# A change to a kernel

A Trainium2 kernel in raw Bass. Each change is traced through the code before it is run; then its result is given, and at the end why.

## The inputs

From the reference program:

~~~python
D_MODEL = 1024
BATCH = 1
SEQ = 256
DEPTH = 2
PLE_DIM = 256
N_EVEN = (DEPTH + 1) // 2
N_ODD = DEPTH // 2
DA_HEADS = 4
DA_HEAD_DIM = 64
DA_V_DIM = 2 * DA_HEAD_DIM
DA_QK_WIDTH = DA_HEADS * 2 * DA_HEAD_DIM
DA_WIDTH = DA_HEADS * DA_V_DIM
ROPE_THETA = 500000.0
ROT_DIM = DA_HEAD_DIM // 4
Q_BLOCK = 128
SC_WIDTH = 512
SC_WIDTH_CONV = 3
EVEN_IN_WIDTH = 3 * DA_QK_WIDTH // 2 * 2 // 2 * 0 + DA_QK_WIDTH * 2 + DA_WIDTH + 3 * SC_WIDTH
GM_WIDTH = D_MODEL
GM_GROUPS = 8
GM_GROUP_CH = GM_WIDTH // GM_GROUPS
GM_CHUNK = 128
D_FF = 2816
N_EXPERTS = 8
TOP_K = 2
MOE_BLOCK = 256
RMS_EPS = 1e-6
LN_EPS = 1e-5
HEAD_DIM = 64
D_MIX = D_MODEL
N_MIXERS = 4
N_GROUP_HEADS = D_MIX // (N_MIXERS * HEAD_DIM)
QB = 128
NEG = -1e30
TINY = 1e-30
BIG = 1e9
SWA_HEADS = N_GROUP_HEADS
SWA_KV_HEADS = 2
SWA_WINDOW = 128
MLA_HEADS = N_GROUP_HEADS
MLA_Q_RANK = 3 * D_MODEL // 16
MLA_KV_RANK = D_MODEL // 8
MLA_NOPE = 64
MLA_ROPE = 32
MLA_V = 64
ROPE_THETA_2 = 10000.0
NSA_CMP_LEN = 32
def setup_inputs(seed=0):
    out = dict(first_inputs(seed))
    for name, value in second_inputs(seed + 1).items():
        if name != "x":
            out[name + "_2"] = value
    return out
def setup_inputs(seed=0):
    import zlib
    import numpy as np
    out = dict(_drawn_inputs(seed))
    spreads = {}
    factors = {'ln_ple': 3.44,
     'c_ln_b': 4.944,
     'norm_mix_g_2': 8.0,
     'norm_mlp_g_2': 4.542,
     'b_ada_2': 2.674,
     'swa_sinks_2': 28.112,
     'mla_q_norm_g_2': 8.0,
     'mla_kv_norm_g_2': 8.0,
     'nsa_cmp_pos_k_2': 8.0,
     'nsa_cmp_pos_v_2': 31.15,
     'nsa_cmp_k_w1_2': 4.334,
     'nsa_cmp_k_w2_2': 4.198,
     'final_norm_g_2': 8.293}
    for name, (base, spread) in spreads.items():
        noise = np.random.default_rng([zlib.crc32(name.encode()), seed]).standard_normal(out[name].shape)
        drawn = base * np.exp(spread * noise) if base else spread * noise
        out[name] = jnp.asarray(drawn.astype(out[name].dtype))
    for name, factor in factors.items():
        out[name] = (out[name] * factor).astype(out[name].dtype)
    return out
~~~

## The kernel

This version passes the check below. Parts that the changes do not touch are left out, as marked.

~~~python
import math
from contextlib import ExitStack
import numpy as np
import concourse.bass as bass
from concourse import mybir
F32 = mybir.dt.float32
F32R = mybir.dt.float32r
I32 = mybir.dt.int32
U32 = mybir.dt.uint32
ALU = mybir.AluOpType
ACT = mybir.ActivationFunctionType
AX = mybir.AxisListType
P = 128
D = 1024
S = 256
KT = D // P
QB = S // P
BANK = 512
# ... lines 19 to 21 left out
PAIRS = 3
MOE_PAIRS = 4
F1 = 2816
NE = 8
# ... lines 26 to 30 left out
LN_EPS = 1e-5
# ... lines 32 to 54 left out
W_MOE = W_COUT + 4
W_PLE1 = W_MOE + 3 * J1 * NE
W_BLK = W_PLE1 + 5
B_IN, B_V, B_SMALL, B_CMP, B_OUT, B_MLP = 0, 3, 9, 10, 12, 16
B_ALL = B_MLP + 2 * J2
SLOTS = W_BLK + 2 * B_ALL
# ... lines 61 to 88 left out
def buffers_of_halves():
    moe = range(2 * W_MOE, 2 * W_PLE1)
    buffer = [(m - moe.start) % MOE_PAIRS if m in moe else m % PAIRS for m in range(2 * SLOTS)]
    held, before = {}, []
# ... lines 93 to 107 left out
def slots_by_expert():
    out = []
    for e in range(NE):
# ... lines 111 to 117 left out
for _n, _w in [("gain", 80), ("subln", 1), ("conv", 12), ("invf", 1), ("bs", 8), ("router", 64),
               ("iota", 8), ("c", 8), ("bada", 64), ("mlag", 6), ("pos", 64), ("nsac", 2 * NCMP), ("ident", P),
# ... lines 120 to 122 left out
    _at += _w
NCOLS = _at
FIRST_COLS = COLS["cmpw2"][0]
# ... lines 126 to 132 stand in the diff
        return [("diff", qb, hg) for hg in range(2) for qb in range(QB)]
    return [(kind, qb, 0) for kind in ("swa", "moba", "nsas", "nsaw", "mla", "nsac") for qb in range(QB)]
def score_bank(block_layer, g, i):
    return 0 if block_layer is None or i <= TAIL else 2 * (g % 2)
def mix_bank(block_layer, g):
    return 6 + g % 2 if block_layer is None else 6
# ... lines 139 to 145 left out
def build(nc, a, out):
    stream, consts, pos, lam_in, ln_rows, w_s, sinks, bada_rows, fin_row, x_in = (
        a[n] for n in ("stream", "consts", "pos", "lam", "ln_rows", "w_s", "sinks", "bada_rows", "fin_row", "x"))
    with ExitStack() as ctx:
# ... lines 150 to 153 left out
        ps = ctx.enter_context(nc.psum_tensor("ps", [P, 8, BANK], F32))
# ... lines 155 to 161 left out
        resid = sb("resid", [P, QB, D])
        xT = sb("xT", [P, KT, S])
        rows = sb("rows", [P, QB, D])
# ... lines 165 to 169 left out
        stat = sb("stat", [P, 16])
# ... lines 171 to 180 left out
        mv = sb("mv", [P, 2, 2])
# ... lines 182 to 189 left out
        gate = sb("gate", [P, QB, NE + 1])
        most = sb("most", [P, 8])
# ... lines 192 to 198 left out
        ident = col("ident")
# ... lines 200 to 205 left out
        v_rows = arena[:, 2048:4096].rearrange("p (b n) -> p b n", b=QB)
# ... lines 207 to 243 left out
        def bank(b, n=1):
            return ps[:, b:b + n, :].rearrange("p b n -> p (b n)")
# ... lines 246 to 259 left out
        root_asked = sem("root_asked")
        root_ready = sem("root_ready")
        rows_scaled = sem("rows_scaled")
# ... lines 263 to 299 left out
        resid_ready = sem("resid_ready")
        act_ready = sem("act_ready")
        hid_ready = sem("hid_ready")
        ple_gated = sem("ple_gated")
        gelu_done = sem("gelu_done")
# ... lines 305 to 316 left out
        class Pass:
            def __init__(self, name, chunk, landed, hi_ready, lo_ready, done, first_slot):
# ... lines 319 to 333 left out
                self.merged = sem(name + "merged")
# ... lines 335 to 359 left out
        moe = Pass("moe_", 0, landed, hi_ready, lo_ready, half_done, W_MOE)
# ... lines 361 to 364 left out
        def merge_bank(e, t):
            return 0 if (e, t) == (NE - 1, 1) else 6
        def overflowing(eng):
            eng.wait_ge(routed, 1)
            return eng.value_load(most_i[0:1, 0:1], min_val=0, max_val=S) > P
# ... lines 370 to 375 left out
        def _(sp):
            sp.dma_start(resid[:, :, :], x_in.rearrange("(b p) n -> p b n", p=P)).then_inc(resid_in, 16)
# ... lines 378 to 385 left out
            with sp.If(overflowing(sp)):
                sp.wait_ge(lo_ready, 2 * W_PLE1)
# ... lines 388 to 393 left out
            for t in range(QB):
                sp.wait_ge(out_ready, t + 1)
                sp.dma_start(out[t * P:(t + 1) * P, :], rows[:, t, :]).then_inc(out_done, 16)
            sp.wait_ge(out_done, 16 * QB)
        @block.tensor
        def _(pe):
# ... lines 400 to 410 left out
                              start=True, stop=True)
            def rowsT(k):
# ... lines 413 to 421 stand in the diff
                for f in range(4):
                    turn(0, f)
                scaled(2)
                for f in range(KT):
                    if f == 4:
                        for late in range(4, KT):
                            turn(0, late)
                        scaled(3)
                    last = turn(1, f)
                    if f % 2:
                        last.then_inc(rowsT_ready, 1)
                if k != 4:
                    unsplit[0] = KT * NORM_AT[k]
            def x_tile(k):
                if unsplit[0] is not None:
# ... lines 437 to 675 left out
            def ple(layer, n0):
                row_product(n0, 0)
                pe.wait_ge(ple_split, layer + 1)
# ... lines 679 to 684 left out
            pe.wait_ge(ple_gated, 4)
# ... lines 686 to 771 left out
            def moe_turn(s):
                pe.wait_ge(moe.hid_ready, s + 1)
# ... lines 774 to 776 left out
                last.then_inc(moe.hidT_ready, 1)
            def moe_down(s):
                e, j = s // J1, s % J1
                pe.wait_ge(moe.hidT_lo, s + 1)
# ... lines 781 to 789 left out
            def moe_scatter(e, t):
                if t == 0:
                    pe.wait_ge(moe.selT_kept, e + 1)
                    pe.wait_ge(y_split, 2 * e + 2)
                    if e >= 1:
                        pe.wait_ge(moe.merged, 2 * e)
                elif e < NE - 1:
                    pe.wait_ge(moe.merged, 2 * e + 1)
                for h in range(2):
                    c = slice(h * BANK, (h + 1) * BANK)
                    pick = pickT[:, t * P:(t + 1) * P]
                    pe.matmul(ps[:, merge_bank(e, t) + h, :], pick, y_hi[:, c], start=True, stop=False)
                    last = pe.matmul(ps[:, merge_bank(e, t) + h, :], pick, y_lo[:, c], start=False, stop=True)
                last.then_inc(moe.scattered, 1)
            def moe_step(s):
                e, j = s // J1, s % J1
                n, c0 = up_slot(s), P * (e % 2)
                if j == 0:
                    pe.wait_ge(moe.gathered_lo, 2 * e + 2)
                if s >= 2:
                    pe.wait_ge(moe.hid_ready, s - 1)
# ... lines 811 to 816 left out
                if j == 5:
                    for t in range(QB):
                        last = pe.transpose(ps[:, 3, t * P:(t + 1) * P], sel[:, t, :], ident)
                    last.then_inc(moe.selT_ready, 1)
                if j == 7 and e + 1 < NE:
                    pe.wait_ge(moe.merged, 2 * e)
# ... lines 823 to 832 left out
            def expert(w, turn_, x):
# ... lines 834 to 863 left out
                for j in range(J1 + 1):
                    if j < J1:
                        up(n, j % 2, 0)
                    if j == 1:
                        pe.wait_ge(w.merged, e(1, 1))
# ... lines 869 to 883 left out
                for t in range(QB):
                    for h in range(2):
                        last = pe.matmul(ps[:, (4, 2)[t] + h, :], selT[:, t, :], y_rows[:, h * BANK:(h + 1) * BANK],
                                         start=True, stop=True)
                    last.then_inc(w.scattered, 1)
            gather(moe, 1)
            for s in range(STEPS):
# ... lines 891 to 900 stand in the diff
                n0 = W_BLK + l * B_ALL
                if l == 0:
                    pe.wait_ge(ple_gated, 8)
# ... lines 904 to 1037 left out
        def _(dve):
            steps = [0]
            def link(ins):
                steps[0] += 1
                ins.then_inc(dve_step, 1)
                dve.wait_ge(dve_step, steps[0])
            split_at, split_end = [0], [2 * W_PLE1]
# ... lines 1045 to 1062 left out
            def split_to(m_end):
                for m in range(split_at[0], min(m_end, split_end[0])):
                    if m % 2 == 0:
                        for slot in ada_before(m // 2):
                            fold(slot)
                    dve.wait_ge(hi_ready, m + 1)
                    a = m % 2 * HALF
                    hi, lo = half_buffer(m)
                    q = PLACE["work", m // 2]
                    dve.tensor_tensor(lo, ring[:, q % RING, a:a + HALF], hi.bitcast(F32), ALU.subtract)\
                        .then_inc(lo_ready, 1)
                    split_at[0] = m + 1
# ... lines 1075 to 1081 left out
            def root(src, n, scale, eps):
                dve.tensor_scalar(stat[:, 0:n], src, scale, eps, ALU.mult, ALU.add).then_inc(root_asked, 1)
                roots[0] += 1
                dve.wait_ge(root_ready, roots[0])
            norms = [0]
            def sum_of_squares(k, n):
                dve.wait_ge(squared, sum(SQUARES[:k]) + n)
            def ask_root(k, t):
                if k == 6:
                    sum_of_squares(6, 2 * t + 2)
                    m, q = stat[:, 2 * t:2 * t + 1], stat[:, 2 * t + 1:2 * t + 2]
                    dve.tensor_scalar(m, stat[:, 8 + 2 * t:9 + 2 * t], 1.0 / D, RMS_EPS, ALU.mult, ALU.add)
                    link(dve.tensor_scalar(q, stat[:, 9 + 2 * t:10 + 2 * t], 1.0 / D, None, ALU.mult))
                    ins = dve.scalar_tensor_tensor(out=q, in0=m, scalar=RMS_EPS, in1=q, op0=ALU.mult, op1=ALU.add)
                elif t == 0:
                    if SQUARES[k] == 2:
                        link(dve.tensor_tensor_reduce(out=rows[:, 0, :], in0=resid[:, 0, :], in1=resid[:, 0, :],
                                                      scale=1.0, scalar=0.0, op0=ALU.mult, op1=ALU.add,
                                                      accum_out=stat[:, 8:9]))
                    else:
                        sum_of_squares(k, 1)
                    ins = dve.tensor_scalar(stat[:, 0:1], stat[:, 8:9], 1.0 / D, RMS_EPS, ALU.mult, ALU.add)
                else:
                    sum_of_squares(k, SQUARES[k] - 1)
                    link(dve.tensor_scalar(stat[:, 1:2], stat[:, 9:10], 1.0 / D, RMS_EPS, ALU.mult, ALU.add))
                    sum_of_squares(k, SQUARES[k])
                    ins = dve.scalar_tensor_tensor(out=stat[:, 1:2], in0=stat[:, 10:11], scalar=1.0 / D,
                                                   in1=stat[:, 1:2], op0=ALU.mult, op1=ALU.add)
                ins.then_inc(root_asked, 1)
                roots[0] += 1
                asked[t] = roots[0]
            asked = [0, 0]
            def scale(k, t):
                dve.wait_ge(root_ready, asked[t])
                if k == 10:
                    dve.scalar_tensor_tensor(out=rows[:, t, :], in0=resid[:, t, :], scalar=stat[:, t:t + 1],
                                             in1=ln_g, op0=ALU.mult, op1=ALU.mult).then_inc(out_ready, 1)
                else:
                    r = stat[:, 2 * t + 1:2 * t + 2] if k == 6 else stat[:, t:t + 1]
                    src, dst = (rows, resid) if k == 6 else (resid, rows)
                    if k == 4:
                        dve.wait_ge(moe_gain_in, 16)
                        for c in (slice(0, BANK), slice(BANK, D)):
                            ins = dve.scalar_tensor_tensor(out=rows[:, t, c], in0=resid[:, t, c], scalar=r,
                                                           in1=moe_gain[:, c], op0=ALU.mult, op1=ALU.mult)
                            if (t, c.start) != (0, 0):
                                ins.then_inc(rows_scaled, 1)
                        return
# ... lines 1130 to 1142 stand in the diff
                    between()
                if k == 4:
                    for b in range(4):
                        dve.wait_ge(rowsT_ready, 4 * k + b + 1)
                        dve.tensor_copy(xT[:, 2 * b:2 * b + 2, :].rearrange("p f s -> p (f s)"), ps[:, 4 + b, :])\
                            .then_inc(gained, 1)
                    return
                def modulate(f):
                    dve.wait_ge(rowsT_ready, 4 * k + f // 2 + 1)
                    dve.tensor_scalar(xT[:, f, :], ps[:, 4 + f // 2, (f % 2) * S:(f % 2 + 1) * S], gain[:, f:f + 1],
                                      shift[:, f:f + 1], ALU.mult, ALU.add).then_inc(gained, 1)
                turns = {0: (0, 1), 2: (4,), 3: (5,)} if shift is not None else {}
                for f in range(KT):
                    for ahead_ in turns.get(f, ()):
                        modulate(ahead_)
                    dve.wait_ge(normed_hi, KT * NORM_AT[k] + (f + 1 if shift is not None else f // 2 * 2 + 2))
                    hi = x_hi[:, f, :].bitcast(F32)
                    if shift is not None:
                        if f in OWN_TILES:
                            dve.wait_ge(gained, GAINED_AT[k] + OWN_TILES.index(f) + 1)
                        else:
                            dve.wait_ge(modulated, 4 * (k - 6) + ACT_TILES.index(f) + 1)
                        ins = dve.tensor_tensor(x_lo[:, f, :], xT[:, f, :], hi, ALU.subtract)
                    else:
                        ins = dve.scalar_tensor_tensor(out=x_lo[:, f, :], in0=ps[:, 4 + f // 2, (f % 2) * S:(f % 2 + 1) * S],
                                                       scalar=gain[:, f:f + 1], in1=hi, op0=ALU.mult, op1=ALU.subtract)
                    ins.then_inc(normed, 1)
            def gain(k):
                return col("gain", 8 * k, 8)
            branches = [0]
            def add_branch(k, end, gate=None, first_half=0):
                split_to(2 * end)
                branches[0] += 1
                for t in range(QB):
# ... lines 1177 to 1180 left out
                    src = bank(4 + 2 * t, 2)
                    if gate is not None:
                        link(dve.tensor_tensor(rows[:, t, :], src, gate, ALU.mult))
                        src = rows[:, t, :]
                    soon = gate is None or first_half
                    if t == 0:
# ... lines 1187 to 1200 stand in the diff
                def soften(i):
                    kind, qb, hg = groups[i]
                    g = base + i
                    kw = NCMP if kind == "nsac" else P * (qb + 1)
                    src = bank(score_bank(layer, g, i), 2).rearrange("p (u k) -> p u k", u=4)[:, :, 0:kw]
                    sc = score[:, g % 2, :, 0:kw]
                    m = soft[:, g % 4, 0, :]
                    scale = 96.0 ** -0.5 if kind == "mla" else 0.125
# ... lines 1209 to 1226 left out
                    if kind == "nsac":
                        dve.tensor_scalar(m, m, GUARD, -scale, ALU.max, ALU.mult).then_inc(max_ready, 1)
                    else:
                        dve.tensor_scalar(m, m, -scale, None, ALU.mult).then_inc(max_ready, 1)
                def finish(i):
# ... lines 1232 to 1247 left out
                    dst = rows[:, qb, m0:m0 + 256].rearrange("p (u n) -> p u n", u=4)
                    if kind.startswith("nsa"):
                        b = "csw".index(kind[3])
                        if (kind, qb) == ("nsas", 0):
                            dve.wait_ge(gates_ready, layer + 1)
# ... lines 1253 to 1301 left out
            def keep_gated(t):
                for half in range(2):
                    dve.wait_ge(catT_hi, 2 + 2 * t + half + 1)
                    at = slice(None), slice(4 * half, 4 * half + 4), slice(t * P, (t + 1) * P)
                    dve.tensor_tensor(x_lo[at], ps[:, 2 * t + half, :].rearrange("p (f s) -> p f s", f=4),
                                      x_hi[at].bitcast(F32), ALU.subtract).then_inc(catT_kept, 1)
            def keep_cat(count, before, gain=None):
                for n in range(count):
                    dve.wait_ge(catT_hi, before + n + 1)
                    t, h = (n, 0) if count == 2 else (n // 2, n % 2)
                    at = slice(None), slice(4 * h, 4 * h + 4), slice(t * P, (t + 1) * P)
# ... lines 1313 to 1325 left out
            def scale_columns(l, i):
                dve.wait_ge(ada_taken, 2 * l + i + 1)
                dve.scalar_tensor_tensor(out=modg[:, i, :], in0=ada[:, 16 * i + 8:16 * i + 16], scalar=1.0,
                                         in1=gain(6 + 2 * l + i), op0=ALU.add, op1=ALU.mult).then_inc(modg_ready, 1)
# ... lines 1330 to 1428 left out
            dve.tensor_scalar(stat[:, 0:8], stat[:, 8:16], 1.0 / P, RMS_EPS, ALU.mult, ALU.add).then_inc(root_asked, 1)
            roots[0] += 1
            split_to(reach(2 * (W_BCH + 4) + 1))
            dve.wait_ge(root_ready, roots[0])
# ... lines 1433 to 1448 left out
            norm(1, gain(1), next_half=2 * (W_OUT0 + 4) + 2)
            for j in range(J1):
                hidden(j, lambda j: j + 1, W_FFN0 + swiglu_up(j) + 1, True)
            def split_ple(layer):
                split(h_hi[:, 0, :], h_lo[:, 0, :], col("ple", 2 * S * layer, 2 * S)).then_inc(ple_split, 1)
# ... lines 1454 to 1459 stand in the diff
                branches[0] += 1
                for t in range(QB):
# ... lines 1462 to 1465 left out
                    for half in range(2):
                        c = slice(half * BANK, (half + 1) * BANK)
                        dve.wait_ge(ple_gated, 4 * layer + 2 * t + half + 1)
                        link(dve.tensor_tensor(rows[:, t, c], rows[:, t, c], ps[:, 4 + 2 * t + half, :], ALU.mult))
                        ins = dve.tensor_tensor(resid[:, t, c], resid[:, t, c], rows[:, t, c], ALU.add)
                        ins.then_inc(resid_ready, 1)
# ... lines 1472 to 1480 stand in the diff
                take_columns(0, 1)
# ... lines 1482 to 1487 stand in the diff
                dve.wait_ge(gelu_done, 2 * t + 2)
                for half in range(2):
                    ins = dve.bn_stats(bn[:, t, half, :], v_rows[:, t, half * BANK:(half + 1) * BANK])
# ... lines 1491 to 1504 stand in the diff
                dve.tensor_tensor(v_rows[:, t, :], v_rows[:, t, :], ln_b, ALU.add).then_inc(vn_ready, 1)
            split_to(reach(u0 + 5))
            for t in range(QB):
                for half in range(2):
                    dve.wait_ge(gelu_done, 4 + 2 * t + half + 1)
                    dve.wait_ge(spatial_ready, 2 * t + half + 1)
                    for i in range(4):
                        g = 4 * half + i
                        ins = dve.scalar_tensor_tensor(out=rows[:, t, g * P:(g + 1) * P],
# ... lines 1514 to 1550 left out
            dve.memset(most[:, 0:1], 0.0).then_inc(member_ready, 1)
# ... lines 1552 to 1559 left out
            dve.tensor_tensor(place[:, :, 0:NE], place[:, :, 0:NE], member[:, :, :], ALU.add).then_inc(routed, 1)
            dve.wait_ge(routed, 1)
            def select(w, n):
                rank = col("slot", w.chunk * P, P)
                e = slice(n, n + 1) if isinstance(n, int) else bass.ds(n, 1)
                for t in range(QB):
                    pl = place[:, t, e]
                    ins = dve.tensor_scalar(sel[:, t, :], rank, pl, None, ALU.is_equal)
                    if w is second_pass:
                        ins = dve.tensor_scalar(selg[:, t, :], rank, pl, gate[:, t, e], ALU.is_equal, ALU.mult)
# ... lines 1570 to 1576 left out
            def moe_lo(s):
                dve.wait_ge(moe.hidT_hi, s + 1)
                c = 256 * (s % 2)
                dve.tensor_tensor(h_lo[:, s % 2, 0:256], ps[:, 2, c:c + 256], h_hi[:, s % 2, 0:256].bitcast(F32),
# ... lines 1581 to 1588 stand in the diff
                    dve.wait_ge(moe.y_kept, 2 * e + h + 1)
                    dve.tensor_tensor(y_lo[:, c], ps[:, 4 + h, :], y_hi[:, c].bitcast(F32), ALU.subtract)\
                        .then_inc(y_split, 1)
            def moe_step(s):
                e, j = s // J1, s % J1
                n = up_slot(s)
                if s >= 1:
                    if j == 1 and e >= 1:
                        split_to(reach(2 * n + 1))
                        split_y(e - 1)
# ... lines 1599 to 1601 left out
                        split_to(reach(2 * (n + 1)))
                        moe_lo(s - 1)
                split_to(reach(2 * (n + 2)))
# ... lines 1605 to 1611 stand in the diff
                if j == 8 and e + 1 < NE:
                    take(moe, [2 * e + 3, 2 * e + 4], P * ((e + 1) % 2))
            def more_experts(w):
                select(w, 0)
                take(w, [1, 2])
                dve.memset(most[:, 2:3], 0.0).then_inc(w.merged, 1)
                with dve.Fori(0, NE // 2) as turn:
                    at = [0]
                    for x in range(2):
                        expert(w, turn, x, at)
            def expert(w, turn, x, at):
                def e(per, plus):
                    return turn * (2 * per) + (x * per + plus)
                def ahead(halves):
                    for m in range(at[0], min(x * EH + halves + PAIRS, BODY)):
                        dve.wait_ge(w.hi_ready, turn * BODY + (2 * w.first + m + 1))
                        a = m % 2 * HALF
                        dve.tensor_tensor(w_lo[:, m % PAIRS, :], ring[:, m // 2 % RING, a:a + HALF],
                                          w_hi[:, m % PAIRS, :].bitcast(F32), ALU.subtract).then_inc(w.lo_ready, 1)
# ... lines 1631 to 1651 left out
                for t in range(QB):
                    dve.wait_ge(w.scattered, e(2, t + 1))
                    ins = dve.tensor_tensor(resid[:, t, :], resid[:, t, :], bank((4, 2)[t], 2), ALU.add)
                ins.then_inc(w.merged, 1)
                dve.wait_ge(w.merged, e(1, 2))
            select(moe, 0)
            take(moe, [1, 2])
            for s in range(STEPS):
# ... lines 1660 to 1680 stand in the diff
            ple(1, 6, gain_finals)
            for l in range(2):
                n0 = W_BLK + l * B_ALL
                if l == 0:
                    norm(6, modg[:, 0, :], ada[:, 0:8], next_half=2 * n0 + 1)
                    for t in range(QB):
                        dve.wait_ge(finals_gained, t + 1)
                        dve.tensor_scalar(resid[:, t, :], rows[:, t, :], stat[:, 2 * t:2 * t + 1], None, ALU.mult)
                else:
# ... lines 1690 to 1692 left out
                    norm(8, modg[:, 0, :], ada[:, 0:8], next_half=2 * n0 + 1, before=first_columns)
                job0 = 10 + IN_SLOTS * l
                h0 = 2 * n0
                lat, roots_of = scratch[:, 3 * S:5 * S], scratch[:, 6 * S:8 * S]
# ... lines 1697 to 1777 left out
        def _(act):
            steps = [0]
            def link(ins):
                steps[0] += 1
                ins.then_inc(act_step, 1)
                act.wait_ge(act_step, steps[0])
            split_at, split_end = [0], [2 * W_PLE1]
            def split_to(m_end):
                for m in range(split_at[0], min(m_end, split_end[0])):
                    q, a = PLACE["work", m // 2], m % 2 * HALF
                    act.wait_ge(landed[q % RING], 16 * (q // RING + 1))
                    if BEFORE[m] >= 0:
                        act.wait_ge(half_done, BEFORE[m] + 1)
                    act.activation(half_buffer(m)[0], ring[:, q % RING, a:a + HALF], ACT.Copy).then_inc(hi_ready, 1)
                    split_at[0] = m + 1
            def slots_done(n):
                split_to(reach(2 * n))
# ... lines 1795 to 1800 stand in the diff
                if k == 6:
                    for t in range(QB):
                        act.wait_ge(resid_ready, added + 2 * t + 2)
                        square(resid[:, t, :], scratch[:, t * D:(t + 1) * D], 8 + 2 * t)
                        act.wait_ge(finals_gained, t + 1)
                        act.wait_ge(squared, sum(SQUARES[:k]) + 2 * t + 1)
                        square(rows[:, t, :], scratch[:, t * D:(t + 1) * D], 9 + 2 * t)
                        if t == 0:
                            split_to(splits)
                    return
                if SQUARES[k] == 3:
                    act.wait_ge(resid_ready, added + 2)
                    square(resid[:, 0, :], scratch[:, 0:D], 8)
                if splits is not None:
                    split_to(splits)
                for h in range(2):
                    if k:
# ... lines 1818 to 1824 stand in the diff
                    act.wait_ge(rowsT_ready, 4 * k + f // 2 + 1)
                    return ps[:, 4 + f // 2, (f % 2) * S:(f % 2 + 1) * S]
                def modulate(f):
                    i = (k - 6) % 2
                    act.activation(xT[:, f, :], tile_(f), ACT.Identity, scale=modg[:, i, f:f + 1],
                                   bias=ada[:, 16 * i + f:16 * i + f + 1]).then_inc(modulated, 1)
                if k >= 6:
                    act.wait_ge(modg_ready, k - 5)
                turns = {0: 2, 2: 3, 4: 6, 6: 7}
                for f in range(KT):
                    if k < 6:
                        ins = act.activation(x_hi[:, f, :], tile_(f), ACT.Copy, scale=col("gain", 8 * k + f, 1))
                    else:
                        if f in turns:
                            modulate(turns[f])
                        if f in OWN_TILES:
                            act.wait_ge(gained, GAINED_AT[k] + OWN_TILES.index(f) + 1)
                        else:
# ... lines 1843 to 1848 stand in the diff
            for l in range(2):
                act.dma_start(sink[:, l, :], sinks[l].partition_broadcast(P)).then_inc(params_in, 16)
# ... lines 1851 to 1853 left out
            def keep_tiles(dst, count, n0, first=0):
                for s in range(first, count):
                    slots_done(n0 + s + 1)
                    act.activation(dst[:, 2 * s:2 * s + 2, :].rearrange("p a s -> p (a s)"),
# ... lines 1858 to 1870 left out
            def attention_parts(layer):
                groups = attention_groups(layer)
                base = GROUP_BASE[0 if layer is None else layer + 1]
                def exps(i):
# ... lines 1875 to 1878 left out
                    for u in range(4):
                        o = head_of(kind, u)
                        sc = score[:, g % 2, u, 0:kw]
                        ins = act.activation(sc, sc, ACT.Exp, bias=soft[:, g % 4, 0, u:u + 1],
                                             scale=96.0 ** -0.5 if kind == "mla" else 0.125,
                                             accum_out=soft[:, g % 4, 1, o:o + 1])
                    ins.then_inc(exp_ready, 1)
                def keep(i):
# ... lines 1887 to 1893 left out
                    act.activation(probT[0:kp, g % 2, 0:4 * nkb, :].rearrange("p a b -> p (a b)"),
                                   bank(4, 2)[0:kp, 0:4 * nkb * P], ACT.Copy).then_inc(probT_kept, 1)
# ... lines 1896 to 1902 left out
            def keep_heads(gain):
                for t in range(QB):
                    act.wait_ge(catT_ready, t + 1)
                    act.activation(h_hi[:, :, :].rearrange("p a (b s) -> p (a b) s", b=2)[:, :, t * P:(t + 1) * P],
                                   ps[:, 4 + 2 * t, :].rearrange("p (f s) -> p f s", f=4),
                                   ACT.Copy, scale=gain).then_inc(catT_hi, 1)
            def keep_cat(count, before, gain=None):
                for n in range(count):
                    act.wait_ge(catT_ready, before + n + 1)
                    t, half = (n, 0) if count == 2 else (n // 2, n % 2)
                    act.activation(x_hi[:, 4 * half:4 * half + 4, t * P:(t + 1) * P],
                                   ps[:, 4 + 2 * t + half, :].rearrange("p (f s) -> p f s", f=4),
                                   ACT.Copy, scale=1.0 if gain is None else gain).then_inc(catT_hi, 1)
# ... lines 1916 to 1928 left out
            act.activation(v1.rearrange("p b n -> p (b n)"), bank(0, 2), ACT.Copy).then_inc(vrows_kept, 1)
# ... lines 1930 to 1950 left out
            norm_hi(1, 2 * (W_OUT0 + 4) + PAIRS)
            for j in range(J1):
# ... lines 1953 to 1961 stand in the diff
                    act.activation(grow[:, n // 2, n % 2 * BANK:(n % 2 + 1) * BANK], ps[:, banks[n], :], ACT.Copy)\
                        .then_inc(gates_kept, 1)
            split_to(2 * W_PLE0 + 1)
            norm_hi(2, 2 * W_PLE0 + PAIRS, lambda: keep_gates(0, (0, 1, 2, 3)))
            ple(0)
            split_to(2 * W_CIN + 1)
            norm_hi(3, 2 * W_CIN + PAIRS)
            act.wait_ge(ada_summed, 2)
            act.dma_start(ln_g, ln_rows[0].partition_broadcast(P)).then_inc(ln_in, 16)
            act.dma_start(ln_b, ln_rows[1].partition_broadcast(P)).then_inc(ln_in, 16)
# ... lines 1972 to 1979 stand in the diff
                    act.activation(x_hi[:, 4 * half:4 * half + 4, t * P:(t + 1) * P],
                                   ps[:, 2 * t + half, :].rearrange("p (f s) -> p f s", f=4), ACT.Copy).then_inc(catT_hi, 1)
# ... lines 1982 to 1987 stand in the diff
            split_to(reach(u0 + 5))
            act.wait_ge(u_first, 1)
# ... lines 1990 to 1999 left out
            square_rows(4, 2 * (W_COUT + 4) + PAIRS)
# ... lines 2001 to 2009 left out
            def moe_hi(s):
                act.wait_ge(moe.hidT_ready, s + 1)
                c = 256 * (s % 2)
                act.activation(h_hi[:, s % 2, 0:256], ps[:, 2, c:c + 256], ACT.Copy).then_inc(moe.hidT_hi, 1)
            def keep_y(e):
                slots_done(down_slot(e * J1 + J1 - 1) + 1)
                for h in range(2):
                    act.activation(y_hi[:, h * BANK:(h + 1) * BANK], ps[:, 4 + h, :], ACT.Copy).then_inc(moe.y_kept, 1)
            def moe_step(s):
# ... lines 2019 to 2026 left out
                act.activation(act_rows[:, s % 2, :], ps[:, s % 2, 0:256], ACT.Silu).then_inc(moe.act_ready, 1)
                if j == 5:
                    act.wait_ge(moe.selT_ready, e + 1)
                    act.activation(pickT, ps[:, 3, 0:256], ACT.Copy).then_inc(moe.selT_kept, 1)
                if j == 8 and e + 1 < NE:
                    take(moe, [2 * e + 3, 2 * e + 4], P * ((e + 1) % 2))
            def more_experts(w):
                take(w, [1, 2])
                with act.Fori(0, NE // 2) as turn:
                    at = [0]
                    for x in range(2):
                        expert(w, turn, x, at)
            def expert(w, turn, x, at):
                def e(per, plus):
                    return turn * (2 * per) + (x * per + plus)
                def ahead(halves):
                    for m in range(at[0], min(x * EH + halves + PAIRS, BODY)):
# ... lines 2044 to 2046 left out
                        if m >= PAIRS:
                            act.wait_ge(w.done, turn * BODY + (2 * w.first + m + 1 - PAIRS))
# ... lines 2049 to 2072 left out
                for h in range(2):
                    act.activation(y_rows[:, h * BANK:(h + 1) * BANK], ps[:, 4 + h, :], ACT.Copy)\
                        .then_inc(w.y_kept, 1)
                take(w, [e(2, 3), e(2, 4)])
            take(moe, [1, 2])
            for s in range(STEPS):
# ... lines 2079 to 2091 stand in the diff
                split_to(2 * (n0 + B_IN) + 1)
                norm_hi(6 + 2 * l, 2 * (n0 + B_IN) + PAIRS)
                h0 = 2 * n0
# ... lines 2095 to 2100 left out
                act.activation(v2.rearrange("p b n -> p (b n)"), bank(4, 2), ACT.Copy).then_inc(vrows_kept, 1)
# ... lines 2102 to 2105 left out
                act.activation(gates[:, :, 0:12], ps[:, 7, 0:2 * P].rearrange("p (b n) -> p b n", b=2)[:, :, 96:108],
                               ACT.Sigmoid).then_inc(gates_ready, 1)
                keep_input(n0, 3)
                def keep_queries():
                    act.wait_ge(half_done, h0 + 2 * B_SMALL + 1)
                    act.activation(qm.rearrange("p h s -> p (h s)"), bank(2, 2), ACT.Copy).then_inc(mlaheads_kept, 1)
# ... lines 2112 to 2115 left out
                def keep_values():
                    act.wait_ge(half_done, h0 + 2 * B_SMALL + 2)
                    act.activation(vm.rearrange("p b n -> p (b n)"), bank(2), ACT.Copy).then_inc(mlaheads_kept, 1)
# ... lines 2119 to 2159 left out
        def _(pool):
# ... lines 2161 to 2163 left out
            def root(at, w):
                pool.wait_ge(root_asked, roots[0] + 1)
                pool.tensor_tensor(stat[:, at:at + w], stat[:, at:at + w], neghalf[:, 0:w], ALU.pow)\
                    .then_inc(root_ready, 1)
                roots[0] += 1
            def norm_roots(w=1):
                root(0, w)
                root(w, w)
            norm_roots()
            root(0, 8)
            pool.wait_ge(roped, 1)
            pool.memset(acc_gates, 0.0).then_inc(bias_clear, 1)
            for k in (1, 2, 3):
                norm_roots()
# ... lines 2178 to 2184 stand in the diff
            pool.wait_ge(mixed_kept, GROUP_BASE[1] + 12)
            pool.memset(acc_gates, 0.0).then_inc(bias_clear, 1)
# ... lines 2187 to 2208 left out
        both = np.concatenate([w[:, 256 * j:256 * (j + 1)] for w in (w1, w3)], 1)
        out.append([row_tiles(both[0:512], 4), row_tiles(both[512:1024], 4)])
    return out
def lay_out(i):
# ... lines 2213 to 2237 left out
    for l in range(2):
# ... lines 2239 to 2243 left out
        at = 0
# ... lines 2245 to 2289 left out
    half = 8
# ... lines 2291 to 2368 left out
~~~

## The check

Each version is built for the chip and then run in the instruction-level simulator with its race detector on. The run must end, and the outputs must be finite and agree with the reference within bounds. A version can fail by a data race, a semaphore race, a deadlock, NaN or inf, wrong values, a read of memory that it has not written, or a refusal by the build. The simulator fills memory that was never written with NaN and refuses most reads of bytes that still belong to an earlier tile.

## Change 1, to the kernel above

~~~diff
--- before.py
+++ after.py
@@ -126,7 +126,10 @@
 NORM_AT = {k: i for i, k in enumerate((0, 1, 2, 3, 5, 6, 7, 8, 9))}
 GAINED_AT = {4: 0, 6: 4, 7: 8, 8: 12, 9: 16}
 OWN_TILES, ACT_TILES = (0, 1, 4, 5), (2, 3, 6, 7)
-SQUARES = (2, 3, 3, 3, 3, 2, 4, 3, 3, 3, 3)
+SQUARES = (2, 3, 3, 3, 3, 3, 4, 3, 3, 3, 3)
+RAW = (2, 3, 5)
+SCALED_AT = {k: 3 * i for i, k in enumerate(k for k in range(10) if k not in RAW)}
+ROOTS_AT = {2: 5, 3: 7, 5: 12}
 NORMS = ["mix0", "ffn0", "ple0", "mix1", "ffn1", "ple1", "b0mix", "b0mlp", "b1mix", "b1mlp"]
 def attention_groups(block_layer):
     if block_layer is None:
@@ -413,9 +416,12 @@
                 def turn(t, f):
                     at = ps[:, 4 + f // 2, (f % 2) * S + t * P:(f % 2) * S + (t + 1) * P]
                     c = slice(f * P, (f + 1) * P)
-                    return pe.transpose(at, (resid if k == 6 else rows)[:, t, c], ident)
+                    return pe.transpose(at, (resid if k == 6 or k in RAW else rows)[:, t, c], ident)
                 def scaled(n):
-                    pe.wait_ge(rows_scaled, 3 * k + n)
+                    if k in RAW:
+                        pe.wait_ge(resid_ready, 4 * (k - 1) + 1 + n)
+                    else:
+                        pe.wait_ge(rows_scaled, SCALED_AT[k] + n)
                 if k in (1, 4, 6, 7, 9):
                     keep_warm(18, 2)
                 scaled(1)
@@ -891,10 +897,13 @@
                 moe_step(s)
             moe_turn(STEPS - 1)
             moe_down(STEPS - 1)
-            for t in range(QB):
-                moe_scatter(NE - 1, t)
             with pe.If(overflowing(pe)):
+                for t in range(QB):
+                    moe_scatter(NE - 1, t)
                 more_experts(second_pass)
+            with pe.Else():
+                for t in range(QB):
+                    moe_scatter(NE - 1, t)
             rowsT(5)
             ple(1, W_PLE1)
             for l in range(2):
@@ -1130,13 +1139,14 @@
                     for c in [slice(0, D)] if t == 0 else [slice(0, BANK), slice(BANK, D)]:
                         dve.tensor_scalar(dst[:, t, c], src[:, t, c], r, None, ALU.mult).then_inc(rows_scaled, 1)
             def norm(k, gain, shift=None, next_half=None, before=None, between=None, early=False):
-                if not early:
+                if not early and k not in RAW:
                     ask_root(k, 1)
                 if before is not None:
                     before()
                 if next_half is not None:
                     split_to(next_half)
-                scale(k, 1)
+                if k not in RAW:
+                    scale(k, 1)
                 if next_half is not None:
                     split_to(next_half + 1)
                 if between is not None:
@@ -1187,14 +1197,18 @@
                         dve.tensor_tensor(resid[:, t, :], resid[:, t, :], src, ALU.add).then_inc(resid_ready, 2)
                         if first_half:
                             split_to(2 * end + first_half)
-                    if t == (0 if soon else 1):
+                    if t == (0 if soon else 1) and k not in RAW:
                         ask_root(k, 0)
                     if t == 1:
                         for h in range(2):
                             c = slice(h * BANK, (h + 1) * BANK)
                             dve.tensor_tensor(resid[:, t, c], resid[:, t, c], src[:, c], ALU.add)\
                                 .then_inc(resid_ready, 1)
-                scale(k, 0)
+                if k not in RAW:
+                    scale(k, 0)
+            def late_roots(k):
+                ask_root(k, 0)
+                ask_root(k, 1)
             def attention_parts(layer):
                 groups = attention_groups(layer)
                 base = GROUP_BASE[0 if layer is None else layer + 1]
@@ -1454,6 +1468,7 @@
             add_branch(2, W_FFN0 + 3 * J1)
             norm(2, gain(2), next_half=2 * W_PLE0 + 1)
             split_ple(0)
+            late_roots(2)
             def ple(layer, k, last=None):
                 n = (W_PLE0, W_PLE1)[layer] + 5
                 split_to(2 * n)
@@ -1472,9 +1487,10 @@
                         if last is not None and half == 1:
                             dve.wait_ge(resid_ready, 4 * (k - 1) + 2 * t + 2)
                             last(t)
-                        if (t, half) == (1, 0):
+                        if (t, half) == (1, 0) and k not in RAW:
                             ask_root(k, 0)
-                scale(k, 0)
+                if k not in RAW:
+                    scale(k, 0)
             ple(0, 3)
             def both_columns():
                 take_columns(0, 0)
@@ -1482,6 +1498,7 @@
             norm(3, gain(3), next_half=2 * W_CIN + 1, between=both_columns)
             for i in range(2):
                 scale_columns(0, i)
+            late_roots(3)
             u0 = 2 * (W_CIN + 4)
             split_to(reach(u0))
             for t in range(QB):
@@ -1491,14 +1508,14 @@
                 link(ins)
                 link(dve.bn_aggr(mv[:, t, :], bn[:, t].rearrange("p a b -> p (a b)")))
                 link(dve.tensor_copy(stat[:, 8 + t:9 + t], mv[:, t, 1:2]))
-            dve.tensor_scalar(stat[:, 0:2], stat[:, 8:10], 1.0, LN_EPS, ALU.mult, ALU.add).then_inc(root_asked, 1)
+            dve.tensor_scalar(stat[:, 4:6], stat[:, 8:10], 1.0, LN_EPS, ALU.mult, ALU.add).then_inc(root_asked, 1)
             roots[0] += 1
             split_to(reach(u0 + 1))
             dve.wait_ge(root_ready, roots[0])
             dve.wait_ge(ln_in, 16 * 3)
             for t in range(QB):
                 split_to(reach(u0 + 2 * t + 1))
-                link(dve.tensor_scalar(v_rows[:, t, :], v_rows[:, t, :], mv[:, t, 0:1], stat[:, t:t + 1],
+                link(dve.tensor_scalar(v_rows[:, t, :], v_rows[:, t, :], mv[:, t, 0:1], stat[:, 4 + t:5 + t],
                                        ALU.subtract, ALU.mult))
                 link(dve.tensor_tensor(v_rows[:, t, :], v_rows[:, t, :], ln_g, ALU.mult))
                 split_to(reach(u0 + 2 * t + 2))
@@ -1581,8 +1598,9 @@
                                   ALU.subtract).then_inc(moe.hidT_lo, 1)
             def moe_merge(e, t):
                 dve.wait_ge(moe.scattered, 2 * e + t + 1)
-                dve.scalar_tensor_tensor(out=resid[:, t, :], in0=bank(merge_bank(e, t), 2), scalar=gate[:, t, e:e + 1],
-                                         in1=resid[:, t, :], op0=ALU.mult, op1=ALU.add).then_inc(moe.merged, 1)
+                return dve.scalar_tensor_tensor(out=resid[:, t, :], in0=bank(merge_bank(e, t), 2),
+                                                scalar=gate[:, t, e:e + 1], in1=resid[:, t, :],
+                                                op0=ALU.mult, op1=ALU.add)
             def split_y(e):
                 for h in range(2):
                     c = slice(h * BANK, (h + 1) * BANK)
@@ -1605,7 +1623,7 @@
                 dve.wait_ge(moe.act_ready, s + 1)
                 dve.tensor_tensor(hid_rows[:, s % 2, :], act_rows[:, s % 2, :], ps[:, s % 2, 256:512], ALU.mult)                    .then_inc(moe.hid_ready, 1)
                 if e >= 1 and j in (2, 3):
-                    moe_merge(e - 1, j - 2)
+                    moe_merge(e - 1, j - 2).then_inc(moe.merged, 1)
                 if j == 6 and e + 1 < NE:
                     dve.wait_ge(moe.selT_ready, e + 1)
                     select(moe, e + 1)
@@ -1660,21 +1678,25 @@
                 moe_step(s)
             split_to(reach(2 * down_slot(STEPS - 1)))
             moe_lo(STEPS - 1)
-            more = overflowing(dve)
             split_to(2 * W_PLE1)
-            split_y(NE - 1)
-            for t in range(QB):
-                moe_merge(NE - 1, t)
-            dve.wait_ge(moe.merged, 2 * NE)
-            with dve.If(more):
+            split_end[0] = 2 * SLOTS
+            with dve.If(overflowing(dve)):
+                split_y(NE - 1)
+                for t in range(QB):
+                    moe_merge(NE - 1, t).then_inc(moe.merged, 1)
+                dve.wait_ge(moe.merged, 2 * NE)
                 more_experts(second_pass)
-            split_end[0] = 2 * SLOTS
-            dve.memset(most[:, 1:2], 0.0).then_inc(resid_ready, 4)
-            dve.wait_ge(resid_ready, 20)
-            ask_root(5, 0)
-            scale(5, 0)
-            norm(5, gain(5), next_half=2 * W_PLE1 + 1)
+                split_to(2 * W_PLE1 + 1)
+                dve.memset(most[:, 1:2], 0.0).then_inc(resid_ready, 4)
+            with dve.Else():
+                split_at[0] = 2 * W_PLE1
+                split_y(NE - 1)
+                split_to(2 * W_PLE1 + 1)
+                for t in range(QB):
+                    moe_merge(NE - 1, t).then_inc(resid_ready, 2)
+            norm(5, gain(5))
             split_ple(1)
+            late_roots(5)
             def gain_finals(t):
                 dve.wait_ge(fin_in, 16)
                 dve.tensor_tensor(rows[:, t, :], resid[:, t, :], ln_g, ALU.mult).then_inc(finals_gained, 1)
@@ -1795,6 +1817,8 @@
                 act.wait_ge(half_done, 2 * n)
             def square(src, junk, n):
                 act.activation(junk, src, ACT.Square, accum_out=stat[:, n:n + 1]).then_inc(squared, 1)
+            def roots_of(k):
+                act.wait_ge(root_ready, ROOTS_AT[k] + 2)
             def square_rows(k, splits=None):
                 added = 4 * (k - 1)
                 halves = [slice(h * BANK, (h + 1) * BANK) for h in range(2)]
@@ -1818,7 +1842,10 @@
                         act.wait_ge(resid_ready, added + 3 + h)
                     square(resid[:, 1, halves[h]], scratch[:, D + h * BANK:D + (h + 1) * BANK], 9 + h)
             def norm_hi(k, splits=None, between=None):
-                square_rows(k, splits)
+                if k not in RAW:
+                    square_rows(k, splits)
+                elif splits is not None:
+                    split_to(splits)
                 if between is not None:
                     between()
                 def tile_(f):
@@ -1843,6 +1870,8 @@
                             act.wait_ge(modulated, 4 * (k - 6) + ACT_TILES.index(f) + 1)
                         ins = act.activation(x_hi[:, f, :], xT[:, f, :], ACT.Copy)
                     ins.then_inc(normed_hi, 1)
+                if k in RAW:
+                    square_rows(k)
             act.dma_start(con[:, 0:FIRST_COLS], consts[:, 0:FIRST_COLS]).then_inc(consts_in, 16)
             act.dma_start(posi[:, :], pos.partition_broadcast(P)).then_inc(params_in, 16)
             act.dma_start(lamv[:, :], lam_in.partition_broadcast(P)).then_inc(params_in, 16)
@@ -1953,9 +1982,10 @@
                 activations(j, W_FFN0 + swiglu_up(j) + 1, ACT.Silu, True)
             def ple(layer):
                 slots_done((W_PLE0, W_PLE1)[layer] + 4)
+                roots_of((2, 5)[layer])
                 for b in range(4):
-                    act.activation(rows[:, b // 2, (b % 2) * BANK:(b % 2 + 1) * BANK], ps[:, b, :], ACT.Sigmoid)\
-                        .then_inc(ple_gated, 1)
+                    act.activation(rows[:, b // 2, (b % 2) * BANK:(b % 2 + 1) * BANK], ps[:, b, :], ACT.Sigmoid,
+                                   scale=stat[:, b // 2:b // 2 + 1]).then_inc(ple_gated, 1)
             def keep_gates(l, banks):
                 for n in range(4):
                     act.wait_ge(gates_summed, 4 * l + n + 1)
@@ -1972,8 +2002,8 @@
             act.dma_start(ws, w_s).then_inc(ln_in, 16)
             def gelu(dst, b0, t):
                 for half in range(2):
-                    act.activation(dst[:, t, half * BANK:(half + 1) * BANK], ps[:, b0 + 2 * t + half, :], ACT.Gelu)\
-                        .then_inc(gelu_done, 1)
+                    act.activation(dst[:, t, half * BANK:(half + 1) * BANK], ps[:, b0 + 2 * t + half, :], ACT.Gelu,
+                                   scale=stat[:, t:t + 1]).then_inc(gelu_done, 1)
             def keep_gated(t):
                 for half in range(2):
                     act.wait_ge(catT_ready, 2 + 2 * t + half + 1)
@@ -1982,6 +2012,7 @@
             u0 = 2 * (W_CIN + 4)
             split_to(reach(u0 - 1))
             act.wait_ge(half_done, u0)
+            roots_of(3)
             gelu(v_rows, 0, 0)
             split_to(reach(u0))
             gelu(v_rows, 0, 1)
@@ -2079,13 +2110,17 @@
                 moe_step(s)
             split_to(reach(2 * down_slot(STEPS - 1)))
             moe_hi(STEPS - 1)
-            more = overflowing(act)
-            keep_y(NE - 1)
-            with act.If(more):
+            split_end[0] = 2 * SLOTS
+            with act.If(overflowing(act)):
+                keep_y(NE - 1)
                 more_experts(second_pass)
+                split_to(2 * W_PLE1 + PAIRS)
+            with act.Else():
+                split_at[0] = 2 * W_PLE1
+                keep_y(NE - 1)
+                split_to(2 * W_PLE1 + PAIRS)
             act.dma_start(ln_g, fin_row[0].partition_broadcast(P)).then_inc(fin_in, 16)
-            split_end[0] = 2 * SLOTS
-            norm_hi(5, between=lambda: split_to(2 * W_PLE1 + PAIRS))
+            norm_hi(5)
             ple(1)
             for l in range(2):
                 n0 = W_BLK + l * B_ALL
@@ -2178,7 +2213,7 @@
             pool.wait_ge(ln_in, 16 * 3)
             pool.affine_select(out=ws, in_=ws, pattern=[[0, 8], [1, P]], compare_op=ALU.is_ge, fill=0.0,
                                base=0, channel_multiplier=-1).then_inc(ws_masked, 1)
-            root(0, 2)
+            root(4, 2)
             for k in (4, 5):
                 norm_roots()
             norm_roots(2)
~~~

### Trace

1. Inventory, in diff order.
- Constants: SQUARES[5] goes 2 to 3; RAW, SCALED_AT and ROOTS_AT are new.
- PE `rowsT`: for k in RAW it transposes `resid`, and `scaled(n)` waits on `resid_ready`, not `rows_scaled`.
- PE end of MoE: the last scatters move into If/Else arms.
- DVE `norm`, `add_branch`, `ple`: `ask_root` and `scale` are skipped for RAW; `late_roots` asks after the norm.
- DVE layer norm: its roots move to stat[:, 4:6].
- DVE `moe_merge` returns its instruction; the Else arm increments `resid_ready` by 2 per t.
- ACT: `roots_of` waits on `root_ready`; squares run after the `x_hi` copies; Sigmoid and Gelu take `scale=stat[:, t:t+1]`; the MoE tail splits into If/Else.
- Pool: `root(0, 2)` becomes `root(4, 2)`.

2. Constants. Excluding 2, 3 and 5 gives SCALED_AT 0:0, 1:3, 4:6, 6:9, 7:12, 8:15, 9:18. Each remaining norm gives three increments: k = 4 skips only its first slice of four, and the others do one for t = 0 and two for t = 1. The counts agree.
Pool's `root_ready`: norm 0 reaches 2, `root(0, 8)` 3, norm 1 5, norm 2 7, norm 3 9, the layer norm 10, norm 4 12, norm 5 14. `ROOTS_AT[k] + 2` gives 7, 9 and 14, matching.

3. `resid_ready` values. Each branch adds 4: t = 0 gives 2, and t = 1 gives one per half (or `ple` gives one per half throughout). For k = 2 the waits `4 * (k - 1) + 1 + n` are 6, 7, 8: t = 0 added, first half of t = 1 added, second half added. For k = 5 they are 18, 19, 20; the Else arm steps 18 then 20, the If arm jumps to 20. Every value is reached, so no hang comes from here. As to the data transposed, `turn(1, 0..3)` reads columns 0 to 511 of `resid[:, 1]` after 7, and `turn(1, 4..7)` the rest after 8. The source reads are ordered.

4. Destinations of those transposes. `turn` writes `ps[:, 4 + f // 2, ...]`: f = 0..3 go to banks 4 and 5, f = 4, 5 to bank 6, f = 6, 7 to bank 7. Are those banks free at each wait for k = 2? Nothing now goes through `rows`, so only `resid_ready` tells PE that DVE has left the banks. The branch before is `add_branch(2, W_FFN0 + 3 * J1)`, with gate None, so `src = bank(4 + 2 * t, 2)`: banks 4 and 5 for t = 0, 6 and 7 for t = 1. In order:
- `scaled(1)`, resid_ready >= 6: t = 0's add has completed, so banks 4 and 5 are free. `turn(0, 0..3)` writes them. Closed by the `.then_inc(resid_ready, 2)` on that add.
- `scaled(2)`, resid_ready >= 7: half 0 of t = 1 has completed, so bank 6 has been read. Half 1 reads `src[:, c]` for columns 512 to 1023, which is bank 7, and is signalled only by 8.
- `turn(1, 0..3)` writes banks 4 and 5 again, in other columns.
- At f == 4 the code runs `for late in range(4, KT): turn(0, late)` and only afterwards `scaled(3)`. `turn(0, 6)` and `turn(0, 7)` write bank 7 with only value 7 held.

5. Does anything else order the half-1 read of bank 7 before `turn(0, 6)`? Between `scaled(2)` and the late turns stand four transposes and a `then_inc`; no wait. `keep_warm` runs only for k in (1, 4, 6, 7, 9). PE's earlier waits precede `scaled(2)` and cannot imply the later DVE add. DVE issues half 1 after half 0 with no wait on PE. In the version before, `scaled(2)` waited for a `rows_scaled` increment from `scale(k, 1)`, issued after both halves' adds, so bank 7 had been consumed; removing `scale` removed that ordering.
The Trainium skill's PSUM page says a TensorE write with a VectorE read in one bank and quadrant at once is a collision, not arbitrated. Here it is the same bytes too: `turn(0, 6)` writes columns 0 to 127 of bank 7 and `turn(0, 7)` columns 256 to 383, both inside the 512 that the add reads.

6. k = 3 repeats it. In `ple(0, 3)` the (1, 0) half's add raises `resid_ready` to 11, which satisfies `scaled(2)`. The (1, 1) half then multiplies `rows` by `ps[:, 4 + 2 * t + half, :]`, bank 7, after that increment. `pe.wait_ge(ple_gated, 4)` in the PE code concerns ACT's gates, not this DVE read. The late turns of `rowsT(3)` can overwrite bank 7 before the product is formed.

7. k = 5 does not repeat it in the Else arm: the t = 0 merge frees banks 6 and 7 before 18, the t = 1 merge reads banks 0 and 1, and `split_y` read banks 4 and 5 before the scatter's `y_split` wait. In the If arm the increment of 4 follows the final `w.merged` wait.

8. Stat lifetimes. Could the layer norm overwrite the Gelu scales? It now uses stat 4:6, in both `root(4, 2)` and `stat[:, 4 + t:5 + t]`, while Gelu reads 0:2. `bn` results reuse stat 8:10 only after `late_roots(3)` read the squares, an order that DVE's wait on `gelu_done` gives, since ACT's Gelu comes after `roots_of(3)`. ACT's norm-3 squares overwrite 8 to 10 after `roots_of(2)`, hence after DVE's reads. These close.

9. Scaling legality. A per-token factor commutes with the gain and the product, and ACTIVATE takes a [P, 1] pointer scale, so Sigmoid and Gelu of `r * y` are the intended values. `resid` is rewritten in `ple` only after `ple_gated`, which follows the squares through `root_ready`. `scratch[:, 0:D]` at k = 5 is newly written, but its other users are largely left out.

10. Weighing. The counts and the algebra hold. The fault met first is in norm 2: PE transposes into bank 7 with no wait ordering them after DVE's second-half read of it, and norm 3 has the same gap. The ordering is missing on every run, whatever the timing, so the race detector should report it before wrong values are compared. Forecast: failure by a data race on PSUM.

Verdict before the run: it fails with a data race (chance of passing: 8 in 100).

### Result

The version failed with a data race.

~~~text
PsumBankConflict: PSUM bank conflict (core 0): PE WRITE(ps) and the earlier DVE READ(ps) both use PSUM bank 7, partitions 0-31, and nothing orders them: the earlier instruction is DVE instruction #300 and engine PE is only synchronized with DVE instructions through #299.
Prior Instruction I-15765 : DVE TensorTensor out=[dt.float32@resid_set+1536:[[2048, 128], [1, 512]]] in=[dt.float32@resid_set+1536:[[2048, 128], [1, 512]], dt.float32@ps_set+3584:[[4096, 128], [1, 512]]] op=AluOpType.add  update:S[resid_ready]++1
Current Instruction I-3819 :  PE Matmult out=[dt.float32@ps_set+3584:[[4096, 128], [1, 128]]] in=[dt.float32@con_set+346:[[4570, 128], [1, 128]], dt.float32@resid_set+768:[[2048, 128], [1, 128]]] start_tensor_calc=True stop_tensor_calc=True is_transpose=True tile_size=(128, 128) tile_position=(0, 0) 
~~~

## Trying a fix

Step 4 already found this, and step 5 shows that no other order exists. PE's `turn(0, 6)` writes bank 7 at `ps_set+3584`, while DVE #300, the half-1 add of `add_branch(2, ...)`, reads it; PE is synchronized only through #299. `scaled(3)` must precede the late turns, which also cures step 6's norm 3.

~~~diff
--- before.py
+++ after.py
@@ -431,7 +431,7 @@
                 for f in range(KT):
                     if f == 4:
+                        scaled(3)
                         for late in range(4, KT):
                             turn(0, late)
-                        scaled(3)
                     last = turn(1, f)
                     if f % 2:
~~~

Values 8 for norm 2 and 12 for norm 3 come from DVE's last read of bank 7, so the late turns now follow it. The other norms wait only for their last scaled slice, which DVE issues with no wait on PE, so no cycle or count changes. The remaining risk is a fault hidden so far: the later writes of `scratch`, the new arms around the last expert, or a left-out use of `stat` or `rows`. Chance of passing: 77 in 100.

The patched version passed the check.

The run confirms one order on the simulator, not on a chip: `scaled(3)` before the late turns clears the race. The patch cures it but over-orders: outside RAW, the late turns now also wait for the second scaled slice of t = 1, which they neither read nor need for their banks. Norm 5 waits for no scaled slice, contrary to "The other norms wait only for their last scaled slice": its `scaled(3)` waits for `resid_ready` 20. The patch adds no order there, because the value steps from 18 to 20 or jumps to 20, so `scaled(2)`, which asks for 19, is already met only at 20. "`scaled(3)` must precede the late turns" is too wide: late = 4 and 5 write bank 6, free at 7. At norm 3, 12 comes from the add behind the linked bank-7 read.

## Why change 1 failed

The rule that decides the case is in the skill's PSUM page: two engines on one bank and quadrant must be ordered. Before the change, `scaled(2)` needed a `rows_scaled` increment from `scale(k, 1)`, issued after both adds. A chip is exposed to harm too, since the page says a collision is not arbitrated and corrupts reads, and here PE also overwrites columns the add still needs.

The trace in hindsight. Steps 4 and 5 decided it. One count in step 5 is off: two `then_inc` calls, at f = 1 and f = 3, stand between `scaled(2)` and the late turns, not one. Neither is a wait, so the conclusion holds.

Step 6's second race, norm 3, was not reached in the failing version. By the code it holds: (1, 0) brings `resid_ready` to 11, which meets `scaled(2)`, while (1, 1) still multiplies by bank 7. The patched version does not have it, because its early `scaled(3)` waits for 12.

Step 7's clearance of k = 5 recounts correctly: `merge_bank(7, 1)` is 0, so its last merge reads banks 0 and 1. Step 9 left the `scratch` users to left-out lines. The ACT If/Else tail was listed in step 1 but never traced. The patched version leaves it as the change wrote it and passes; no printed line tells which arm the inputs take, so the other arm is not shown to be sound.

To carry over. When a wait moves from a late semaphore to an earlier one that counts a producer's parts, list every PSUM bank or SBUF range written after each wait value, and check that each earlier part which uses it is counted by that value or ordered in some other way.
